# A change to a kernel

A Trainium2 kernel in raw Bass. Each change is traced through the code before it is run; then its result is given, and at the end why.

## The inputs

From the reference program:

~~~python
D_MODEL = 1024
BATCH = 1
SEQ = 256
DEPTH = 2
N_MIXERS = 2
DN_HEADS = 8
DN_HEAD_DIM = 128
DN_DIM = DN_HEADS * DN_HEAD_DIM
DN_CONV = 4
DN_CHUNK = 64
DN_IN = 4 * DN_DIM + 2 * DN_HEADS
MB_HEADS = 8
MB_HEAD_DIM = D_MODEL // MB_HEADS
MB_DIM = MB_HEADS * MB_HEAD_DIM
MB_BLOCK = 256
MB_TOPK = 3
MB_QCHUNK = 16
D_FF = 4 * D_MODEL
RMS_EPS = 1e-6
N_DN_LAYERS = (DEPTH + 1) // 2
N_MB_LAYERS = DEPTH // 2
DEPTH_2 = 1
CHUNK = 64
Q_BLOCK = 128
MEM_LEN = 256
HEAD_DIM = 64
BR_W = 512
N_BRANCH = 4
A_HEADS = BR_W // (2 * HEAD_DIM)
F_HEADS = BR_W // HEAD_DIM
CONV_W = BR_W
CONV_K = 31
SC_W = BR_W
SC_K = 3
IN_COLS = 3 * BR_W + (3 * BR_W + F_HEADS) + 2 * CONV_W + 3 * SC_W
X_HEADS = 4
X_HEAD_DIM = 128
X_W = X_HEADS * X_HEAD_DIM
D_FF_2 = 2816
FFN_K = 3
EPS = 1e-6
_drawn_inputs = setup_inputs
def setup_inputs(seed=0):
    out = dict(first_inputs(seed))
    for name, value in second_inputs(seed + 1).items():
        if name != "x":
            out[name + "_2"] = value
    return out
def setup_inputs(seed=0):
    import zlib
    import numpy as np
    out = dict(_drawn_inputs(seed))
    spreads = {}
    factors = {'dn_out_norm_g': 3.51,
     'b_fgt_2': 33.992,
     'lam_q1_2': 7.963,
     'lam_k1_2': 5.698,
     'lam_k2_2': 5.034,
     'diff_norm_2': 2.888,
     'b_glu_2': 8.0,
     'conv_dw_b_2': 4.078,
     'conv_ln_g_2': 2.929,
     'conv_ln_b_2': 8.0,
     'b_gate_2': 8.0,
     'ffn_dw_b_2': 3.634,
     'mlp_norm_g': 2.805}
    for name, (base, spread) in spreads.items():
        noise = np.random.default_rng([zlib.crc32(name.encode()), seed]).standard_normal(out[name].shape)
        drawn = base * np.exp(spread * noise) if base else spread * noise
        out[name] = __import__('jax').numpy.asarray(drawn.astype(out[name].dtype))
    for name, factor in factors.items():
        out[name] = (out[name] * factor).astype(out[name].dtype)
    return out
~~~

## The kernel

This version passes the check below. Parts that the changes do not touch are left out, as marked.

~~~python
from contextlib import ExitStack
import concourse.bass as bass
from concourse import mybir
F32 = mybir.dt.float32
F32R = mybir.dt.float32r
I32 = mybir.dt.int32
ALU = mybir.AluOpType
ACT = mybir.ActivationFunctionType
AX = mybir.AxisListType.X
P = 128
T = 256
NT = T // P
D = 1024
KT = D // P
# ... lines 15 to 19 left out
EPS = 1e-6
class Mark:
    def __init__(self, sem, value, step=0):
        self.sem, self.value, self.step = sem, value, step
# ... lines 24 to 26 left out
class Signal:
    def __init__(self, sem):
        self.sem, self.count = sem, 0
    def next(self):
        self.count += 1
        return Mark(self.sem, self.count)
    def many(self, n):
        return [self.next() for _ in range(n)]
    def loop(self, iterations, n):
        out = [Mark(self.sem, self.count + k + 1, n) for k in range(n)]
        self.count += n * iterations
        return out
class Use:
    def __init__(self, bank, n, step=0):
        self.bank, self.n, self.step, self.ps = bank, n, step, bank.ps
        self.filled, self.freed = bank.filled, bank.freed
# ... lines 43 to 47 left out
        self.ps, self.filled, self.freed, self.count = ps, filled, freed, 0
    def use(self):
        self.count += 1
        return Use(self, self.count - 1)
# ... lines 52 to 57 left out
        self.sem, self.n = sem, 0
# ... lines 59 to 67 left out
        self.uba, self.uss, self.squares, self.on_d, self.y = uba, uss, squares, on_d, y
        self.pe_cum, self.dve_cum, self.uc, self.last = pe_cum, dve_cum, uc, last
        self.pe_turn, self.act_copy = pe_turn, act_copy
class Block:
    def __init__(self, U, use=None, dst=None, tokens=False, scale=1.0, uses=None):
        self.U, self.use, self.dst, self.tokens, self.scale, self.uses = U, use, dst, tokens, scale, uses
# ... lines 74 to 82 left out
class Attention:
    def __init__(self, e, scores, max, exp, normalise, turn, turned, values, y_hi, y_lo, diff, ready,
                 squares=None, root=None, scaled=None, turn_y=None):
        self.e, self.diff, self.ready = e, diff, ready
        self.scores, self.turn, self.values, self.turn_y = scores, turn, values, turn_y
        self.exp, self.turned, self.squares, self.y_hi = exp, turned, squares, y_hi
        self.max, self.normalise, self.scaled, self.y_lo = max, normalise, scaled, y_lo
        self.root = root
def build(nc, A, out):
    ctx = ExitStack()
    with ctx:
        def sb(name, shape, dt=F32, c=ctx):
            return c.enter_context(nc.sbuf_tensor(name, shape, dt))
        def sem(name):
            return ctx.enter_context(nc.semaphore(name))
# ... lines 98 to 100 left out
        xhi = sb("xhi", [P, KT, T], F32R)
        xlo = sb("xlo", [P, KT, T], F32R)
# ... lines 103 to 108 left out
        ident = sb("ident", [P, P])
        ones = sb("ones", [P, P])
# ... lines 111 to 118 left out
        common = sb("common", [P, 9848])
# ... lines 120 to 130 left out
        G, O = banks[:4], banks[4:]
# ... lines 132 to 145 left out
        x_hi = Signal(sem("x_hi"))
# ... lines 147 to 167 left out
        def rows(W, row):
# ... lines 169 to 191 left out
        def split_hi(act, U, n=0, i=0):
# ... lines 193 to 200 left out
            nc.scalar.activation(whi[:, s, :], raw[:, r, :], ACT.Copy).then_inc(hi_ready, 1)
# ... lines 202 to 226 left out
        def first_product(pe, use, norm):
            wh, wl = wview(whi, 0, KT), wview(wlo, 0, KT)
            pe.wait_ge(use.freed, use.n)
            for half in range(2):
                tiles = [(f, k) for f in range(2) for k in range(4 * half, 4 * half + 4)]
                for q in (half, 2 + half):
                    pe.wait_ge(norm.hi[q].sem, norm.hi[q].value)
                if half:
                    pe.wait_ge(hi_ready, 1)
                else:
                    pe.wait_ge(first_hi.sem, first_hi.value)
                for f, k in tiles:
                    fs = slice(f * P, (f + 1) * P)
                    ins = pe.matmul(use.ps[:, f * T:(f + 1) * T], wh[:, k, fs], xhi[:, k, :], start=(f == 0 and k == 0),
                                    stop=False, skip_group_check=True)
                    if f == 0 and k == 0:
                        ins.then_inc(unit_begun, 1)
                if half:
                    pe.wait_ge(lo_ready, 1)
                else:
                    pe.wait_ge(first_lo.sem, first_lo.value)
                for f, k in tiles:
                    fs = slice(f * P, (f + 1) * P)
                    pe.matmul(use.ps[:, f * T:(f + 1) * T], wl[:, k, fs], xhi[:, k, :], start=False, stop=False,
                              skip_group_check=True)
                for q in (half, 2 + half):
                    pe.wait_ge(norm.parts[q].freed, norm.parts[q].n + 1)
                for f, k in tiles:
                    fs = slice(f * P, (f + 1) * P)
                    ins = pe.matmul(use.ps[:, f * T:(f + 1) * T], wh[:, k, fs], xlo[:, k, :], start=False,
                                    stop=(f == 1 and k == KT - 1), skip_group_check=True)
            ins.then_inc(use.filled, 1)
# ... lines 259 to 272 left out
        def narrow_copy(act, use, n):
            act.wait_ge(use.filled, use.n + 1)
            nc.scalar.activation(head_rows[0:n, 0:T], use.ps[0:n, 0:T], ACT.Copy).then_inc(use.freed, 1)
        def narrow_turn(pe, use, turned, n):
            pe.wait_ge(use.freed, use.n + 1)
            if turned.n:
                pe.wait_ge(turned.freed, turned.n)
            for t in range(NT):
                ins = pe.transpose(turned.ps[:, n * t:n * t + n], head_rows[0:n, t * P:(t + 1) * P], ident[0:n, 0:n])
            ins.then_inc(turned.filled, 1)
        def wview(w, s, k):
            return w[:, s, :].rearrange("p (k n) -> p k n", k=k)
        def gemm_features(pe, U, use, ahi, alo, n=0, i=0, kts=KT, wk0=0, begins=True, norm=None):
            s = U % RING
            pe.wait_ge(lo_ready, at_unit(U + 1, n, i))
            if use.n:
                pe.wait_ge(use.freed, use.at(i))
            wh, wl = wview(whi, s, KT), wview(wlo, s, KT)
            order = [(f, k) for f in range(2) for k in range(kts)]
            if norm:
                order = [(f, k) for half in range(2) for f in range(2) for k in range(4 * half, 4 * half + 4)]
            for f, k in order:
                if norm and f == 0 and k % 4 == 0:
                    for use_ in (norm.parts[k // 4], norm.parts[2 + k // 4]):
                        pe.wait_ge(use_.freed, use_.n + 1)
                fs = slice(f * P, (f + 1) * P)
                ins = mm3(pe, use.ps[:, f * T:(f + 1) * T], wh[:, wk0 + k, fs], wl[:, wk0 + k, fs],
                          ahi[:, k, :], alo[:, k, :], f == 0 and k == 0,
                          f == 1 and k == kts - 1, begins and f == 0 and k == 0)
            ins.then_inc(use.filled, 1)
        def features_part(pe, U, use, ahi, alo, first, last):
            s = U % RING
            if first == 0:
                pe.wait_ge(lo_ready, U + 1)
                if use.n:
                    pe.wait_ge(use.freed, use.n)
            wh, wl = wview(whi, s, KT), wview(wlo, s, KT)
            for n in range(first, last):
                f, k = n // KT, n % KT
                fs = slice(f * P, (f + 1) * P)
                ins = mm3(pe, use.ps[:, f * T:(f + 1) * T], wh[:, k, fs], wl[:, k, fs], ahi[:, k, :], alo[:, k, :],
                          n == 0, n == 2 * KT - 1, n == 0)
            if last == 2 * KT:
                ins.then_inc(use.filled, 1)
# ... lines 317 to 329 left out
        def gemm_rows(pe, U, uses, ahi, alo, first=False, last=False, n=0, i=0):
# ... lines 331 to 347 left out
        def gemm_rows_by_tile(pe, Us, uses, operands, ready, first=False, between=None, late=None):
# ... lines 349 to 438 left out
        def load_gain(pool, g, units=0):
            if g < len(gains):
                if units:
                    pool.wait_ge(lo_ready, gain_units[g - 2] + units)
# ... lines 443 to 471 left out
        gain_spread = Signal(sem("gain_spread")).many(2)
        def transposed_norm(src, g_ap, src_ready, dst_hi, dst_lo, spread=None):
# ... lines 474 to 514 left out
            def act_part(act, q):
                act.wait_ge(uses[q].filled, uses[q].n + 1)
                nc.scalar.activation(part(dst_hi, q), ps4(q), ACT.Copy).then_inc(hi[q].sem, 1)
# ... lines 518 to 603 left out
        def act_hand_over(act, norm, last, kv=None):
# ... lines 605 to 615 left out
        def dve_hand_over(dve, add, norm, last, kv=None):
# ... lines 617 to 630 left out
        def pe_hand_over(pe, norm, kv=None, spare=0, ahead=0):
# ... lines 632 to 747 left out
        HN = 8
        qkv = extra[:, 96:96 + 6144].rearrange("p (f t) -> p f t", f=24)
        zt = common[:, 0:2048].rearrange("p (f t) -> p f t", f=8)
        sq = common[:, 2048:6144].rearrange("p (f t) -> p f t", f=16)
# ... lines 752 to 757 left out
        xt = [v.rearrange("p (h n) -> p h n", h=4) for v in (common[:, 9216:9728], dn_x[:, :])] + dk
# ... lines 759 to 767 left out
        yt = [common[:, 6144 + 1024 * g:7168 + 1024 * g] for g in range(2)]
        LEVELS = 6
        HALF_ROWS = [slice(0, 64), slice(64, P)]
# ... lines 771 to 781 left out
        msn = smo[:, 32:64]
        def deltanet_in(norm):
            W = A["dn_w_in"][0]
            units = [unit(features(W, 256 * u)) for u in range(12)]
# ... lines 786 to 834 stand in the diff
                                                     ACT.Silu).then_inc(silus[u].sem, 1)
            def act_square(act, u):
                act.wait_ge(silus[u].sem, silus[u].value)
                s2 = slice(2 * u, 2 * u + 2)
                nc.scalar.activation(sq[:, s2, :], qkv[:, s2, :], ACT.Square).then_inc(squares[u].sem, 1)
# ... lines 840 to 845 stand in the diff
                        finish_unit(act, u - 1)
                    act.wait_ge(uses[u].filled, uses[u].n + 1)
                    for f in range(2):
                        ft = 2 * u + f
                        ins = nc.scalar.activation(qkv[:, ft, :], uses[u].ps[:, f * T:(f + 1) * T], ACT.Copy,
# ... lines 851 to 861 left out
                    elif u == 6:
# ... lines 863 to 876 left out
            def dve_scalars(dve, u):
# ... lines 878 to 885 left out
                elif u == 5:
# ... lines 887 to 895 left out
                elif u == 7:
# ... lines 897 to 901 left out
                elif u == 9:
                    dve.wait_ge(ugc.filled, ugc.n + 1)
# ... lines 904 to 915 stand in the diff
                    dve.wait_ge(first_tap[u].sem, first_tap[u].value)
                    for j in (2, 1, 0):
# ... lines 918 to 928 left out
                                ins.then_inc(dve_self.sem, dve_self.add(1))
                    dve_scalars(dve, u)
# ... lines 931 to 941 stand in the diff
            act.wait_ge(b.use.filled, b.use.n + 1)
            nc.scalar.activation(zt[:, 2 * j:2 * j + 2, :], two(b.use.ps[:, :]), func).then_inc(b.use.freed, 1)
        def deltanet_chains(proj):
            B = G + O
            una, ugc, roots, gates_spread = proj.uc
            CH = [(c // 2, c % 2) for c in range(4)]
            z = [z_block(0, B[6]), z_block(1, B[7])]
            uD, uRB, uG, uKQ = [], [], [], []
            for c in range(4):
                a, b, k = (B[0], B[1], B[2]) if c % 2 == 0 else (B[4], B[5], B[3])
                uD.append(a.use())
                uG.append(b.use())
                uKQ.append(k.use())
                uRB.append(k.use())
            uT = [B[n].use() for n in (0, 4, 1, 5)]
            lv = [[(B[2 * c].use(), B[2 * c + 1].use(), B[2 * c].use() if s < 5 else None) for c in range(4)]
                  for s in range(6)]
            uK, uV = [B[0].use(), B[3].use()], [[B[3 * g + 1 + t].use() for t in range(2)] for g in range(2)]
            uU0, uS, uO0 = ([B[3 * g + j].use() for g in range(2)] for j in range(3))
            uKS, uQS, uU1 = ([B[3 * g + j].use() for g in range(2)] for j in range(3))
            uO1 = [B[3 * g].use() for g in range(2)]
            uY = [[B[n].use() for n in pair] for pair in ((1, 2), (0, 3))]
            z += [z_block(2, B[6]), z_block(3, B[7])]
            moved, cleared = Signal(sem("dn_block_moved")).many(4), Signal(sem("dn_block_cleared")).many(4)
            nbk_d = Signal(sem("dn_nbk")).next()
            egc_a, kl_a = Signal(sem("dn_decay")).many(2)
            kdec_d = Signal(sem("dn_decay_dve")).next()
            rq_d = Signal(sem("dn_query_roots")).next()
            keys_spread = Signal(sem("dn_keys_spread")).many(4)
            ident_in = Signal(sem("dn_ident_in")).many(4)
            b_done = Signal(sem("dn_b_done")).many(4)
            z_silu = Signal(sem("dn_z_silu")).next()
            o_ss, o_ms, o_rt = (Signal(sem(n_)).many(2) for n_ in ("dn_o_squares", "dn_o_means", "dn_o_roots"))
            on_d = [Signal(sem(f"dn_on{g}")).many(2) for g in range(2)]
            y_hi, y_lo = ([Signal(sem(f"dn_y_{w}{g}")).many(2) for g in range(2)] for w in ("hi", "lo"))
            q_d = Signal(sem("dn_qs")).many(2)
            def blk(use, hd):
                return use.ps[:, hd * P:(hd + 1) * P]
            def flat(ap):
                return ap.rearrange("p h n -> p (h n)")
            yb_, xi_ = ([flat(v)[:, 0:256].rearrange("p (h n) -> p h n", h=4) for v in w] for w in (yb, xi))
# ... lines 983 to 991 left out
            def four(pe, use, lhs, rhs):
                free(pe, use)
                for hd in range(4):
                    ins = pe.matmul(blk(use, hd), lhs(hd), rhs(hd), start=(hd == 0), stop=(hd == 3),
                                    skip_group_check=True)
# ... lines 997 to 1006 left out
            def four_blocks(pe, use, lhs, rhs):
                free(pe, use)
                for hd in range(4):
                    for b, rows in enumerate(HALF_ROWS):
                        ins = pe.matmul(sub(use, hd, rows), lhs(hd, b, rows), rhs(hd, b, rows), start=(hd == 0),
                                        stop=(hd == 3), skip_group_check=True)
                ins.then_inc(use.filled, 1)
            def turn_blocks(pe, use, src):
                free(pe, use)
                for hd in range(4):
                    for rows in HALF_ROWS:
                        ins = pe.matmul(sub(use, hd, rows), src(hd, rows), ident[rows, rows], start=(hd == 0),
                                        stop=(hd == 3), skip_group_check=True)
                ins.then_inc(use.filled, 1)
            def pe_z(pe, j, a, b):
                features_part(pe, z[j].U, z[j].use, xhi, xlo, a, b)
            def pe_decays(pe, c):
                pe.wait_ge(gates_spread[c].sem, gates_spread[c].value)
                free(pe, uD[c])
                pe.matmul(uD[c].ps[:, :], lowerk, flat(dgu[c]), start=True, stop=True).then_inc(uD[c].filled, 1)
# ... lines 1027 to 1031 left out
                four(pe, uKQ[c], lambda hd: kt_(g, hd, t), lambda hd: qt_(g, hd, t))
            def pe_keys(pe, c):
                pe.wait_ge(keys_spread[c].sem, keys_spread[c].value)
                free(pe, uRB[c])
                pe.matmul(uRB[c].ps[:, :], ones[:, :], flat(dgb[c]), start=True, stop=True).then_inc(uRB[c].filled, 1)
            def pe_turn_first(pe, c):
                pe.wait_ge(b_done[c].sem, b_done[c].value)
                turn_blocks(pe, uT[c], lambda hd, rows: xt[c][rows, hd, 0:64])
            def pe_setup(pe):
                pe_decays(pe, 0)
                pe_decays(pe, 1)
# ... lines 1043 to 1049 stand in the diff
                pe_keys(pe, 0)
                pe_decays(pe, 3)
                pe_z(pe, 0, 4, 7)
                pe_keys(pe, 1)
                pe_gram(pe, 2)
                pe_z(pe, 0, 7, 11)
                pe_turn_first(pe, 0)
                pe_gram(pe, 3)
                pe_cross(pe, 2)
                pe_z(pe, 0, 11, 16)
                pe_turn_first(pe, 1)
                pe_cross(pe, 3)
                pe_z(pe, 1, 0, 3)
                pe_keys(pe, 2)
                pe_z(pe, 1, 3, 8)
                pe_keys(pe, 3)
                pe_z(pe, 1, 8, 12)
                pe_turn_first(pe, 2)
                pe_z(pe, 1, 12, 16)
                pe_turn_first(pe, 3)
            def pe_levels(pe):
                for s in range(5):
                    for c in range(4):
                        use = lv[s - 1][c][2] if s else uT[c]
                        pe.wait_ge(use.freed, use.n + 1)
                        four_blocks(pe, lv[s][c][0], lambda hd, b, rows: bm[c][rows, hd, 64 * b:64 * b + 64],
                                    lambda hd, b, rows: xi_[c][rows, hd, :])
                    for c in range(4):
                        pe.wait_ge(lv[s][c][0].freed, lv[s][c][0].n + 1)
                        four_blocks(pe, lv[s][c][1], lambda hd, b, rows: yb_[c][rows, hd, :],
                                    lambda hd, b, rows: xt[c][rows, hd, 0:64])
                    for c in range(4):
                        pe.wait_ge(lv[s][c][1].freed, lv[s][c][1].n + 1)
                        turn_blocks(pe, lv[s][c][2], lambda hd, rows: xt[c][rows, hd, 0:64])
                first, second = HALF_ROWS
                for c in range(4):
                    use = lv[5][c][0]
                    pe.wait_ge(lv[4][c][2].freed, lv[4][c][2].n + 1)
                    free(pe, use)
                    for hd in range(4):
                        ins = pe.matmul(sub(use, hd, second), bm[c][first, hd, second], xi_[c][first, hd, :],
                                        start=(hd == 0), stop=(hd == 3), skip_group_check=True)
                    ins.then_inc(use.filled, 1)
                for c in range(4):
                    use = lv[5][c][1]
                    pe.wait_ge(lv[5][c][0].freed, lv[5][c][0].n + 1)
                    pe.wait_ge(moved[c].sem, moved[c].value)
                    free(pe, use)
                    for hd in range(4):
                        ins = pe.matmul(sub(use, hd, first), yb_[c][second, hd, :], xt[c][second, hd, second],
                                        start=(hd == 0), stop=(hd == 3), skip_group_check=True)
                    ins.then_inc(use.filled, 1)
            def pe_output(pe):
# ... lines 1103 to 1108 left out
                for g in range(2):
                    pe.wait_ge(lv[5][2 * g][1].freed, lv[5][2 * g][1].n + 1)
# ... lines 1111 to 1123 left out
                for g in range(2):
                    pe.wait_ge(lv[5][2 * g + 1][1].freed, lv[5][2 * g + 1][1].n + 1)
# ... lines 1126 to 1147 left out
            def act_exp(act, c):
# ... lines 1149 to 1151 left out
                nc.scalar.activation(flat(dk[c % 2]), uD[c].ps[:, :], ACT.Exp).then_inc(uD[c].freed, 1)
# ... lines 1153 to 1159 left out
            def act_ident(act, c):
                act.wait_ge(uG[c].freed, uG[c].n + 1)
                nc.scalar.activation(xt[c][:, :, 0:64], bc3(block_ident, 4), ACT.Copy).then_inc(ident_in[c].sem, 1)
            def act_turned(act, c, use):
                act.wait_ge(use.filled, use.n + 1)
                nc.scalar.activation(flat(xi_[c]), use.ps[:, 0:256], ACT.Copy).then_inc(use.freed, 1)
            def act_move_block(act, c):
                rows = HALF_ROWS[1]
                nc.scalar.activation(xt[c][rows, :, rows], xt[c][rows, :, 0:64], ACT.Copy).then_inc(moved[c].sem, 1)
            def act_clear_block(act, c):
                rows = HALF_ROWS[1]
                act.wait_ge(moved[c].sem, moved[c].value)
                nc.scalar.activation(xt[c][rows, :, 0:64], bc3(ident[rows, 0:64], 4), ACT.Copy)\
                    .then_inc(cleared[c].sem, 1)
            def act_setup(act):
# ... lines 1175 to 1180 left out
                act_exp(act, 2)
                act_keys(act, 2)
                act_exp(act, 3)
                act_keys(act, 3)
                nc.scalar.activation(kdec[:, 0, :], kdec[:, 0, :], ACT.Exp).then_inc(kl_a.sem, 1)
                act_turned(act, 0, uT[0])
                act_ident(act, 2)
                act_z(act, z[0], 0, ACT.Copy)
                act_turned(act, 1, uT[1])
                act_ident(act, 3)
                act_turned(act, 2, uT[2])
                act_z(act, z[1], 1, ACT.Copy)
                act_turned(act, 3, uT[3])
            def act_levels(act):
                for s in range(6):
                    for c in range(4):
                        use = lv[s][c][0]
                        act.wait_ge(use.filled, use.n + 1)
                        rows = slice(0, P) if s < 5 else HALF_ROWS[1]
                        nc.scalar.activation(flat(yb_[c])[rows], use.ps[rows, 0:256], ACT.Copy).then_inc(use.freed, 1)
                    if s < 2:
                        split_hi(act, z[s].U)
                    elif s == 2:
                        for b in z[0:2]:
                            act.wait_ge(b.use.freed, b.use.n + 1)
                        nc.scalar.activation(zt[:, 0:4, :], zt[:, 0:4, :], ACT.Silu).then_inc(z_silu.sem, 1)
                        proj.act_copy(act)
                    if s < 5:
                        for c in range(4):
                            act_turned(act, c, lv[s][c][2])
                            if s == 4:
                                act_move_block(act, c)
                for c in range(4):
                    act_clear_block(act, c)
            def act_copy(act, dst, use):
                act.wait_ge(use.filled, use.n + 1)
                nc.scalar.activation(flat(dst), use.ps[:, :], ACT.Copy).then_inc(use.freed, 1)
# ... lines 1218 to 1223 left out
            def act_output(act):
                act.wait_ge(kdec_d.sem, kdec_d.value)
                act.wait_ge(rq_d.sem, rq_d.value)
                for g in range(2):
                    act.wait_ge(uK[g].filled, uK[g].n + 1)
                    for hd in range(4):
                        n = 4 * g + hd
                        ins = nc.scalar.activation(kd[g][:, hd, :], blk(uK[g], hd), ACT.Copy,
                                                   scale=kdec[:, 0, n:n + 1])
                    ins.then_inc(uK[g].freed, 1)
                for g in range(2):
                    act_copy(act, uu[g][0], uU0[g])
# ... lines 1236 to 1249 left out
                for g in range(2):
                    for pr in range(2):
                        act.wait_ge(uY[g][pr].freed, uY[g][pr].n + 1)
                        nc.scalar.activation(parts[g][pr][0], ytmp(g, pr), ACT.Copy).then_inc(y_hi[g][pr].sem, 1)
# ... lines 1254 to 1274 left out
            def dve_matrices(dve, c):
# ... lines 1276 to 1283 left out
                nc.vector.tensor_tensor(flat(at[c]), uKQ[c].ps[:, :], flat(dk[c % 2]), ALU.mult)\
                    .then_inc(uKQ[c].freed, 1)
                dve.wait_ge(uG[c].filled, uG[c].n + 1)
                nc.vector.tensor_tensor(flat(bm[c]), uG[c].ps[:, :], flat(dk[c % 2]), ALU.mult)\
                    .then_inc(uG[c].freed, 1)
            def dve_first(dve, c):
                dve.wait_ge(uG[c].freed, uG[c].n + 1)
                dve.wait_ge(uRB[c].filled, uRB[c].n + 1)
                nc.vector.tensor_tensor(flat(bm[c]), uRB[c].ps[:, :], flat(bm[c]), ALU.mult)\
                    .then_inc(uRB[c].freed, 1)
                dve.wait_ge(uRB[c].freed, uRB[c].n + 1)
                dve.wait_ge(ident_in[c].sem, ident_in[c].value)
                for rows in HALF_ROWS:
                    ins = nc.vector.copy_predicated(xt[c][rows, :, 0:64], bc3(levels[rows, 0, :].bitcast(I32), 4),
                                                    bm[c][rows, :, rows])
                ins.then_inc(b_done[c].sem, 1)
            def dve_setup(dve):
                dve_scales(dve)
# ... lines 1302 to 1308 stand in the diff
                dve_first(dve, 2)
                dve_first(dve, 3)
# ... lines 1311 to 1313 left out
                dve.wait_ge(roots[0].sem, roots[0].value)
                nc.vector.tensor_scalar(rsq[:, 0:16], rsq[:, 0:16], 128.0 ** -0.5, None, ALU.mult)\
                    .then_inc(rq_d.sem, 1)
            def dve_levels(dve):
                for s in range(6):
                    for c in range(4):
                        use = lv[s][c][1]
                        dve.wait_ge(use.filled, use.n + 1)
                        if s < 5:
                            nc.vector.copy_predicated(xt[c][:, :, 0:64], bc3(levels[:, s + 1, :].bitcast(I32), 4),
                                                      packed(use.ps)).then_inc(use.freed, 1)
                        else:
                            nc.vector.tensor_copy(xt[c][HALF_ROWS[0], :, HALF_ROWS[1]], packed(use.ps[HALF_ROWS[0]]))\
                                .then_inc(use.freed, 1)
                    if s < 2:
                        split_lo(dve, z[s].U)
            def dve_values(dve, g, t):
                dve.wait_ge(uV[g][t].filled, uV[g][t].n + 1)
                for hd in range(4):
# ... lines 1333 to 1397 left out
            def pool_first(pool):
                pool.wait_ge(una.freed, una.n + 1)
                for c in range(2):
                    nc.gpsimd.tensor_copy(xt[c][:, :, 0:64], bc3(block_ident, 4)).then_inc(ident_in[c].sem, 1)
# ... lines 1402 to 1407 left out
            return Part(pe=pe_f, act=act_f, dve=dve_f, pool=pool_f, on_d=on_d[0], y=y_lo, parts=parts[0] + parts[1],
                        pe_turn=pool_first)
# ... lines 1410 to 1446 left out
        def block_copy(act, b):
            act.wait_ge(b.use.filled, b.use.n + 1)
            nc.scalar.activation(b.dst, b.use.ps[:, :], ACT.Copy, scale=b.scale).then_inc(b.use.freed, 1)
# ... lines 1450 to 1458 left out
        def attend(e, q_use, k_use, v_use, q, k, v, n_lane, kind, slopes=None, ydst=None,
# ... lines 1460 to 1558 left out
            def pe_turn(pe):
                for x in t_lanes:
                    pe.wait_ge(p_done[x // per].sem, p_done[x // per].value)
                    if ut[x].n:
                        pe.wait_ge(ut[x].freed, ut[x].n)
                    for _, _, a_, b_ in blocks:
                        ins = pe.transpose(ut[x].ps[:, b_:b_ + P], buf[x][:, a_:a_ + P], ident[:, :])
                    ins.then_inc(ut[x].filled, 1)
            def act_turn(act):
                for x in t_lanes:
                    act.wait_ge(ut[x].filled, ut[x].n + 1)
                    nc.scalar.activation(buf[x], ut[x].ps[:, 0:W_], ACT.Copy).then_inc(ut[x].freed, 1)
            def pe_values(pe):
                if v_use:
                    pe.wait_ge(v_use.freed, v_use.n + 1)
                for n, x in enumerate(t_lanes):
                    pe.wait_ge(ut[x].freed, ut[x].n + 1)
                    if kind == "diff":
# ... lines 1577 to 1579 left out
                        pe.matmul(u.ps[:, 0:P], buf[x][:, 0:P], v(n, 0), start=True, stop=True,
                                  skip_group_check=True)
                        pe.matmul(u.ps[:, P:2 * P], buf[x][:, P:2 * P], v(n, 0), start=True, stop=False,
                                  skip_group_check=True)
                        pe.matmul(u.ps[:, P:2 * P], buf[x][:, 2 * P:3 * P], v(n, 1), start=False,
                                         stop=True, skip_group_check=True).then_inc(u.filled, 1)
# ... lines 1586 to 1603 left out
                    pe.matmul(o[:, 0:256], v(x, 0), buf[x][:, 0:256], start=True, stop=False,
                              skip_group_check=True)
                    if full:
                        ins = pe.matmul(o[:, 0:256], v(x, 1), buf[x][:, 256:512], start=False, stop=True,
                                        skip_group_check=True)
                    else:
                        ins = pe.matmul(o[:, P:2 * P], v(x, 1), buf[x][:, 256:384], start=False, stop=True,
                                        skip_group_check=True)
# ... lines 1612 to 1614 left out
            if kind != "diff":
                def act_y(act):
                    for n, u in enumerate(uv):
                        act.wait_ge(u.filled, u.n + 1)
                        nc.scalar.activation(ydst(0, n), u.ps[:, 0:w], ACT.Copy).then_inc(y_hi[n].sem, 1)
# ... lines 1620 to 1624 left out
                return Attention(e=e, scores=pe_scores, max=dve_max, exp=act_exp, normalise=dve_scale, turn=pe_turn,
                            turned=act_turn, values=pe_values, y_hi=act_y, y_lo=dve_y,
# ... lines 1627 to 1663 left out
            def act_y2(act):
                act.wait_ge(uy.filled, uy.n + 1)
                nc.scalar.activation(ydst(0, 0), uy.ps[:, :], ACT.Copy, scale=diff_g8).then_inc(y_hi[0].sem, 1)
                nc.scalar.activation(mx[:, 44:45], ra[:, 0:1], ACT.Copy).then_inc(y_hi[1].sem, 1)
# ... lines 1668 to 1671 left out
            return Attention(e=e, scores=pe_scores, max=dve_max, exp=act_exp, normalise=dve_scale, turn=pe_turn,
                        turned=act_turn, values=pe_values, squares=act_ss, root=pool_rt, scaled=dve_on,
# ... lines 1674 to 1710 left out
        def moba(norm, WO):
            W = A["mb_w_in"][0]
# ... lines 1713 to 1719 left out
            heads = []
# ... lines 1721 to 1775 left out
        def forget_gates(norm):
# ... lines 1777 to 1786 left out
            def pe_turn(pe):
                narrow_turn(pe, un, ug, 8)
            def act_copy(act):
                narrow_copy(act, un, 8)
            def pe_cum(pe):
# ... lines 1792 to 1796 left out
                pe.matmul(uc.ps[:, 8:16], upper[:, :], lf[:, 8:16], start=False, stop=True,
                                  skip_group_check=True).then_inc(uc.filled, 1)
# ... lines 1799 to 1833 left out
            def dve_cum(dve):
                dve.wait_ge(uc.filled, uc.n + 1)
                nc.vector.tensor_copy(c_col, uc.ps[:, 0:16]).then_inc(uc.freed, 1)
            return Part(pe=pe_f, act=act_f, dve=dve_f, pe_cum=pe_cum, dve_cum=dve_cum, uc=uc, pe_turn=pe_turn,
                        act_copy=act_copy)
        def block2(norm, gates0):
            W = A["w_in_2"][0]
# ... lines 1841 to 1843 left out
            turn = [0]
# ... lines 1845 to 1930 left out
            u_ready = Signal(sem("conv_u_ready")).many(2)
# ... lines 1932 to 1945 left out
            diag_done = Signal(sem("diag_done")).many(2)
# ... lines 1947 to 1963 left out
            heads, acc, gate_uses, ln = [], [], {}, []
# ... lines 1965 to 2037 left out
            def pe_var(pe):
# ... lines 2039 to 2041 left out
                for t in range(NT):
                    for f in range(4):
                        ins = pe.matmul(uvv.ps[:, t:t + 1], sqv[:, f, t * P:(t + 1) * P], ones[:, 0:1],
                                        start=(t == 0 and f == 0), stop=(t == 1 and f == 3),
                                        skip_group_check=True)
# ... lines 2047 to 2060 left out
            def pe_spread(pe):
# ... lines 2062 to 2064 left out
                pe.matmul(ur.ps[:, 0:T], ones[:, :], roots, start=True, stop=True).then_inc(ur.filled, 1)
# ... lines 2066 to 2070 left out
            def act_silu(act):
# ... lines 2072 to 2077 left out
                nc.scalar.activation(bhi[:, 8:12, :], conv_y, ACT.Copy).then_inc(s_a.sem, 1)
# ... lines 2079 to 2235 left out
        def memory_block(j, norm):
# ... lines 2237 to 2241 left out
            def act_f(act):
                act.wait_ge(b.use.filled, b.use.n + 1)
                dst = xk[:, 2 * j:2 * j + 2, :] if j < 2 else xv[:, :, 256 * (j - 2):256 * (j - 1)]
                nc.scalar.activation(dst, two(b.use.ps[:, :]), ACT.Copy).then_inc(b.use.freed, 1)
            return Part(pe=pe_f, act=act_f, last=b.use, y=b.U)
        def cross_attention(norm, kv):
            W = A["w_xq_2"][0]
# ... lines 2249 to 2277 left out
        def conv_mlp(norm):
            W, WD = A["w_up_2"][0], A["w_down_2"][0]
# ... lines 2280 to 2374 left out
            z_y, z_mid, z_pr, z_hi, z_lo = (Signal(sem(f"ffn_last_{n_}")).many(2)
# ... lines 2376 to 2392 left out
            def act_last(act):
# ... lines 2394 to 2399 left out
                for f in range(2):
                    act.wait_ge(z_pr[f].sem, z_pr[f].value)
                    nc.scalar.activation(hhi[:, z.p, f, :], z_part(prod[z.p], f), ACT.Copy).then_inc(z_hi[f].sem, 1)
# ... lines 2403 to 2485 left out
        def narrow(n, loaded, hi_m, lo_m):
            def act_f(act):
                act.wait_ge(loaded, 16)
                act.wait_ge(narrow_padded, 1)
                nc.scalar.activation(smh[:, :, 0:n], smr[:, :, 0:n], ACT.Copy).then_inc(hi_m.sem, 1)
# ... lines 2491 to 2495 left out
        def turned_constants():
# ... lines 2497 to 2504 left out
            def act_f(act):
# ... lines 2506 to 2508 left out
                nc.scalar.activation(fc[:, 3 * P:3 * P + g_rows[3]], use.ps[:, 3 * P:3 * P + g_rows[3]],
                                     ACT.Copy).then_inc(use.freed, 1)
# ... lines 2511 to 2827 left out
~~~

## The check

Each version is built for the chip and then run in the instruction-level simulator with its race detector on. The run must end, and the outputs must be finite and agree with the reference within bounds. A version can fail by a data race, a semaphore race, a deadlock, NaN or inf, wrong values, a read of memory that it has not written, or a refusal by the build. The simulator fills memory that was never written with NaN and refuses most reads of bytes that still belong to an earlier tile. The race detector takes semaphore waits and drains, with what follows from them, as order. Queue order serves between TensorE's matmuls and transposes, except in the row-tile case below; on another engine it does not order a compute instruction's write after an earlier compute instruction's read, whatever the distance. It also counts as data races, when nothing orders them, two engines on one PSUM bank and 32-partition quadrant, reads included; two matmuls from different row tiles of one tiling mode into one bank and quadrant; and two Pool instructions in which different Q7 cores both read or both write the same 16 partitions, the cores being counted from each operand's start partition. A wait on an engine's compute instruction covers its earlier compute instructions. Most reads of SBUF or PSUM bytes last written under another tensor's name are refused, padding included.

## Change 1, to the kernel above

~~~diff
--- before.py
+++ after.py
@@ -786,49 +786,59 @@
             uses = [G[u % 4].use() for u in range(12)]
             una, uba = O[0].use(), O[0].use()
             ugc = O[2].use()
-            uss = {x: O[3].use() for x in (1, 0)}
+            uss = {1: O[3].use(), 0: O[1].use()}
+            ust = {1: O[3].use(), 0: O[1].use()}
+            sum_rows = [common[:, 512 * x:512 * x + 512] for x in range(2)]
             first_tap, silus = a2d.many(12), Signal(sem("dn_silu")).many(12)
             squares = Signal(sem("dn_square")).many(8)
             al, e1, e2, l1 = Signal(sem("dn_scalar_act")).many(4)
             z_d, u_d, g_d = Signal(sem("dn_scalar_dve")).many(3)
             roots = dict(zip((1, 0), Signal(sem("dn_root")).many(2)))
             gates_spread = Signal(sem("dn_gates_spread")).many(4)
-            def pe_square_sum(pe, x, n):
-                if n == 0 and uss[x].n:
-                    pe.wait_ge(uss[x].freed, uss[x].n)
-                t, hd = n // HN, n % HN
-                return pe.matmul(uss[x].ps[:, n:n + 1], sq[:, 8 * x + hd, t * P:(t + 1) * P], ones[:, 0:1],
-                                 start=(n == 0), stop=(n == 15), skip_group_check=True)
+            def pe_square_sums(pe, x):
+                use = uss[x]
+                if use.n:
+                    pe.wait_ge(use.freed, use.n)
+                pe.wait_ge(squares[4 * x + 3].sem, squares[4 * x + 3].value)
+                for j in range(2):
+                    for c in range(4):
+                        ins = pe.matmul(use.ps[32 * c:32 * c + 32, T * j:T * j + T], ones[:, 0:32],
+                                        sq[:, 8 * x + 2 * c + j, :], start=(j == 0), stop=(j == 1),
+                                        skip_group_check=True)
+                ins.then_inc(use.filled, 1)
+            def act_square_sums(act, x):
+                act.wait_ge(uss[x].filled, uss[x].n + 1)
+                nc.scalar.activation(sum_rows[x], uss[x].ps[:, :], ACT.Copy).then_inc(uss[x].freed, 1)
+            def pe_turn_sums(pe, x):
+                pe.wait_ge(uss[x].freed, uss[x].n + 1)
+                if ust[x].n:
+                    pe.wait_ge(ust[x].freed, ust[x].n)
+                for n in range(4):
+                    ins = pe.transpose(ust[x].ps[:, n * P:n * P + P], sum_rows[x][:, n * P:n * P + P], ident[:, :])
+                ins.then_inc(ust[x].filled, 1)
             def pe_in(pe):
                 for u in range(12):
-                    if u == 10:
-                        for n in range(16):
-                            features_part(pe, units[u], uses[u], xhi, xlo, n, n + 1)
-                            if n == 0:
-                                pe.wait_ge(squares[7].sem, squares[7].value)
-                            ins = pe_square_sum(pe, 1, n)
-                        ins.then_inc(uss[1].filled, 1)
-                    elif u == 0:
-                        first_product(pe, uses[0], norm)
-                    else:
-                        gemm_features(pe, units[u], uses[u], xhi, xlo)
+                    gemm_features(pe, units[u], uses[u], xhi, xlo)
                     if u == 0:
                         constants.pe(pe)
                         pe.wait_ge(sm_lo.sem, sm_lo.value)
                         narrow_product(pe, una)
                     elif u == 2:
                         narrow_turn(pe, una, uba, 16)
-                    elif u == 9:
+                    elif u == 8:
                         pe.wait_ge(tables_built, 1)
                         pe.wait_ge(g_d.sem, g_d.value)
                         pe.matmul(ugc.ps[:, 0:16], upper[:, :], sm[:, 48:64], start=True, stop=True,
                                   skip_group_check=True)
                         pe.matmul(ugc.ps[:, 16:24], ones[:, :], sm[:, 48:56], start=False, stop=True,
                                   skip_group_check=True).then_inc(ugc.filled, 1)
-            def pe_query_sums(pe):
-                for n in range(16):
-                    ins = pe_square_sum(pe, 0, n)
-                ins.then_inc(uss[0].filled, 1)
+                    elif u == 9:
+                        pe_square_sums(pe, 1)
+                    elif u == 10:
+                        pe_turn_sums(pe, 1)
+                        pe_square_sums(pe, 0)
+                    elif u == 11:
+                        pe_turn_sums(pe, 0)
             def finish_unit(act, u):
                 act.wait_ge(uses[u].freed, uses[u].n + 1)
                 nc.scalar.activation(qkv[:, 2 * u:2 * u + 2, :], qkv[:, 2 * u:2 * u + 2, :],
@@ -840,6 +850,8 @@
             def act_in(act):
                 for u in range(12):
                     split_hi(act, units[u])
+                    if u >= 10:
+                        act_square_sums(act, 11 - u)
                     if u == 1:
                         narrow_copy(act, una, 16)
                     if u:
@@ -904,12 +916,15 @@
                     link(dve, nc.vector.tensor_copy(gcum, ugc.ps[:, 0:16].rearrange("p (t n) -> p t n", t=2)))
                     nc.vector.tensor_tensor(kdec[:, 0, :], ugc.ps[:, 16:24], gcum[:, 0, :], ALU.subtract)\
                         .then_inc(ugc.freed, 1)
-                elif u == 10:
-                    dve_square_means(dve, 1)
+                elif u >= 10:
+                    dve_square_means(dve, 11 - u)
             def dve_square_means(dve, x):
-                dve.wait_ge(uss[x].filled, uss[x].n + 1)
-                nc.vector.tensor_scalar(msn[:, 16 * x:16 * x + 16], uss[x].ps[:, 0:16], EPS, None, ALU.add)\
-                    .then_inc(uss[x].freed, 1)
+                dve.wait_ge(ust[x].filled, ust[x].n + 1)
+                turned = ust[x].ps[:, :].rearrange("p (j t c r) -> p j t c r", j=2, t=NT, c=4)
+                heads = msn[:, 16 * x:16 * x + 16].rearrange("p (t c j) -> p j t c", t=NT, c=4)
+                for j in range(2):
+                    ins = nc.vector.tensor_scalar(heads[:, j], turned[:, j, :, :, 0], EPS, None, ALU.add)
+                ins.then_inc(ust[x].freed, 1)
             def dve_in(dve):
                 for u in range(12):
                     split_lo(dve, units[u])
@@ -931,11 +946,10 @@
             def pool_in(pool):
                 for x in (1, 0):
                     cs = slice(16 * x, 16 * x + 16)
-                    pool.wait_ge(uss[x].freed, uss[x].n + 1)
+                    pool.wait_ge(ust[x].freed, ust[x].n + 1)
                     nc.gpsimd.tensor_tensor(rsq[:, cs], msn[:, cs], mhalf[:, 0:16], ALU.pow).then_inc(roots[x].sem, 1)
             return Part(pe=pe_in, act=act_in, dve=dve_in, pool=pool_in, uc=(una, ugc, roots, gates_spread),
-                        pe_turn=pe_query_sums, act_copy=lambda act: finish_unit(act, 11),
-                        dve_cum=lambda dve: dve_square_means(dve, 0))
+                        act_copy=lambda act: finish_unit(act, 11))
         def z_block(j, bank):
             return block_of(A["dn_w_in"][0], 3 * D + 256 * j, bank)
         def act_z(act, b, j, func):
@@ -1043,7 +1057,6 @@
                 pe_gram(pe, 0)
                 pe_cross(pe, 0)
                 pe_gram(pe, 1)
-                proj.pe_turn(pe)
                 pe_cross(pe, 1)
                 pe_decays(pe, 2)
                 pe_z(pe, 0, 0, 4)
@@ -1302,7 +1315,6 @@
                 dve_matrices(dve, 0)
                 dve_matrices(dve, 1)
                 dve_first(dve, 0)
-                proj.dve_cum(dve)
                 dve_first(dve, 1)
                 dve_matrices(dve, 2)
                 dve_matrices(dve, 3)
~~~

### Trace

1. Hunks in order.
 - Uses: `uss[0]` moves from `O[3]` to `O[1]`. New `ust` takes a second use of each bank. `sum_rows` is `common[:, 0:512]` and `common[:, 512:1024]`.
 - `pe_square_sum` (32 single-column products) becomes `pe_square_sums`, `act_square_sums` and `pe_turn_sums`.
 - `pe_in`: `first_product` and the interleaved u=10 branch go. The `ugc` products move from u=9 to u=8. Sums and turns follow u=9, 10 and 11.
 - `act_in`: `act_square_sums(11 - u)` for u=10, 11.
 - DVE: `dve_square_means` reads `ust` with a rearranged view, at u=10 and 11.
 - Pool waits on `ust[x].freed`. `Part` loses `pe_turn` and `dve_cum`, and both setup calls go.

2. Arithmetic of the sums. For x=1, j=0, c=0: `ones[:, 0:32]` is stationary, K=128, M=32. The output is partitions 0:32, columns 0:256, from `sq[:, 8]`. A middle trip, j=0, c=3, writes partitions 96:128 from `sq[:, 14]`. The last, j=1, c=3, writes columns 256:512 from `sq[:, 15]`. So row 32c+r, column 256j+t holds the sum for head 2c+j. Does the second group's lack of `start` add onto old data? The PSUM page of the Trainium skill says that a first matmul clears the bits of its whole bank in the quadrants written. Each c starts its own quadrant at j=0, so columns 256:512 have clear bits at j=1 and are overwritten. Output starts 0, 32, 64 and 96 are legal column tiles; all products use the same full row range, so no two row tiles meet.

3. The turn. Transpose n takes 128 columns of `sum_rows` and puts them at `n * P`, with n = 2j + t. Output column n*128 + 32c + r matches "(j t c r)" with 2·2·4·32 = 512. `heads` sends (j, t, c) to 8t + 2c + j. The old index was n = t*HN + hd, and hd = 2c + j, so it agrees. Both operands of each `tensor_scalar` are [128, 2, 4]; only one input is PSUM, and the output is SBUF. Scale is unchanged: sum plus EPS. The four transposes accumulate nothing. This closes.

4. `first_product` is gone: does PE now read `xhi` and `xlo` unordered? The old code waited on `norm.hi[q]` and `norm.parts[q].freed`; the new call passes no `norm`, leaving, beside the `use.freed` wait of its bank, `pe.wait_ge(lo_ready, ...)`, value 1 for unit 0.
 What stands before that increment? `dve_in` is one function whose first call is `split_lo(dve, units[0])`. Its u=0 trip also needs the product of unit 0, which needs the norm, so DVE's norm work has to be queued ahead of `dve_in`. The parts lie in PSUM, which Pool cannot read; their release after the low part is DVE work or ACT work. ACT has the same shape: `act_in` begins with `split_hi(act, units[0])` and later waits `uses[0].filled`, so `act_part` is queued earlier.
 `lo_ready` 1 follows `hi_ready` 1, as a low part needs its high part. A wait on an engine's compute instruction covers its earlier compute instructions, so `lo_ready >= 1` covers both halves of x.
 The bodies of the splits and the final call order are left out. If half of unit 0 is split ahead of the norm, signalled by `first_hi` and `first_lo`, the `lo_ready` increment still belongs to the later half. `unit_begun` rises once in either version. No race follows from the printed lines.

5. Moving `ugc` to after unit 8: PE waits `g_d` there. The printed DVE branches before u=9 are 5 and 7, and DVE trip 7 needs only unit 7. Even a trip-8 producer would need only unit 8, already filled. DVE's wait for `ugc.filled` at u=9 is met earlier than before. The producer of `tables_built` is left out.

6. Cycle through `squares[7]`? PE now waits on it after unit 9 and before unit 10. ACT at u=10 waits on the sums before finishing unit 9, so the square of unit 7 must be issued by ACT trip 9. In the old code PE needed it to complete unit 10, while ACT trip 10 waits `uses[10].filled` straight after `finish_unit`. So the square already had to be issued by trip 9. Trip 9 needs only unit 9, which PE has issued before its wait. No cycle.

7. The last trips.
 - ACT 10: `split_hi(10)`, copy sums 1, finish 9, wait unit 10.
 - PE: unit 10 (needs `lo_ready` 11, whose high part was issued before the copy), turn 1, sums 0.
 - DVE 10: taps, then means 1 after turn 1.
 - ACT 11: `split_hi(11)`, copy sums 0, finish 10.
 - DVE 11: `split_lo(11)`.
 - PE: unit 11, turn 0; then DVE means 0.
 Every wait points to something issued earlier on its engine. Pool takes `roots[1]` and then `roots[0]`, and `rq_d` sees its root earlier than before.

8. Banks. On `O[3]`, with first use n: PE fills, ACT copies and frees to n+1, PE waits n+1 and turns, DVE frees to n+2. `O[1]` has the same pair. Each use gives exactly one fill and one release, so the later `B[5]` and `B[7]` counts hold, provided uses are created in execution order. Could `constants.pe(pe)`, run at u=0, hold a use of `O[1]` created later? Its bank and place of creation are left out; the printed lines show no such inversion.

9. `sum_rows` lies on `zt` columns 0:1024, under the same name `common`. ACT writes all 128 rows before the turn reads them, as `uss[x].freed` orders. Does `act_z` overwrite them too early? It waits `b.use.filled` from `pe_z`, issued by PE after both turns, and that wait covers them. `sq` starts at 2048, so it does not overlap. The places of `dgu` and other scratch are left out.

10. DVE writes two strided sets of `msn`; the release sits on the second and covers the first, so Pool reads complete columns. `sq` is now read earlier than in the old setup phase, so a later writer over it gains distance. The dropped `proj.pe_turn` and `proj.dve_cum` have their printed calls removed; `act_copy` stays.

11. Weighing. The riskiest access is unit 0's read of `xhi` and `xlo` without the norm's own waits. It closes by `split_lo(dve, units[u])` at the head of `dve_in`, with `lo_ready` behind the norm work. Residual doubt lies in unseen users of `O[1]` and of the first 1024 columns of `common`. The index map, column tiles and waits agree, so the forecast is a pass.

Verdict before the run: it passes the check (chance of passing: 75 in 100).

### Result

The version failed with a data race.

~~~text
RaceCondition: Single-core race (core 0)
READ(xhi) without proper synchronization with prior op WRITE(xhi) which is Activation instruction #12, but this READ is only synchronized with Activation instructions through #11.
Prior Instruction I-548 : ACT Activation wait:S[filled3]>=1 out=[dt.float32r@xhi_set+1152:[[2048, 128], [256, 4], [1, 128]]] in=[dt.float32@bank3_set:[[512, 128], [1, 512]], 0, 1, 0] func=ActivationFunctionType.Copy  update:S[x_hi]++1
Current Instruction I-4551 :  PE Matmult out=[dt.float32@bank0_set:[[512, 128], [1, 256]]] in=[dt.float32r@xhi_set+1024:[[2048, 128], [1, 256]], dt.float32r@whi_set+1024:[[8192, 128], [1, 128]]] start_tensor_calc=False stop_tensor_calc=False tile_size=(128, 128) tile_position=(0, 0) 
~~~

## Trying a fix

The PE read at `xhi` element 1024 is k=4, with 256 tokens. ACT's I-548 starts at 1152 = 4·256 + 128 and covers k=4 to 7 of the second token half. PE's order reaches ACT only through #11; that write is #12. For unit 0 the change replaced `first_product` by `gemm_features` without `norm`, so beside the `use.freed` wait of its bank its one wait is `lo_ready` >= 1. Step 4 took that weight signal as proof of the norm; the message shows that it does not cover the last part's high copy. The `norm.parts[q].freed` waits of `first_product` went too. PE must have `norm.hi[q]` before each half reads `xhi`, and `norm.parts[q].freed` before it reads `xlo`. `first_product` supplies both at the right halves, with the `first_hi` and `first_lo` order. Later units follow it in PE's queue; the sums need none of the removed call.

~~~diff
--- before.py
+++ after.py
@@ -819,5 +819,8 @@
             def pe_in(pe):
                 for u in range(12):
-                    gemm_features(pe, units[u], uses[u], xhi, xlo)
+                    if u == 0:
+                        first_product(pe, uses[0], norm)
+                    else:
+                        gemm_features(pe, units[u], uses[u], xhi, xlo)
                     if u == 0:
                         constants.pe(pe)
~~~

Unit 0 again waits on all four `norm.hi` marks and all four part releases, with the order that passed before, and still raises `unit_begun` and `filled` once. Units 1 to 11 inherit that order, so the reads of `xhi` and `xlo` close. The run stopped early, so the new sums are untested: a left-out user of `O[1]` or of the first 1024 columns of `common` could now show. The quadrant starts, index map and waits recount correctly, which outweighs that doubt. Chance of passing: 83 in 100.

The patched version passed the check.

The patched version passed the check; it was not run on a chip. The patch cures the fault with real waits. It gives up only the uniform call for unit 0 and keeps the new sums, the turns and the `ugc` products after unit 8. The pass covers the whole version, so the `norm.hi` waits, the part releases and the `first_hi` and `first_lo` waits were not tested alone. No other printed place needs the same mending.

## Why change 1 failed

The deciding rule is the check's: semaphore waits and drains, with what follows from them, count as order. Before the change, `pe.wait_ge(norm.hi[q].sem, norm.hi[q].value)` protected the reads of `xhi`, and the wait on `norm.parts[q].freed` those of `xlo`. The Trainium skill's architecture page calls engines independent and unsynchronised access to one memory a real hazard, so a chip could read stale `xhi`. Chip behaviour was not run.

The trace in hindsight. Step 4 found the right place and closed it wrongly: "so `lo_ready >= 1` covers both halves of x." It inferred ACT order from unit 0 needing the norm. That need places the norm's copies before ACT's `act.wait_ge(uses[u].filled, uses[u].n + 1)` for unit 0. It does not place them before the first increments of `hi_ready` and `lo_ready`, because the weight split needs no x. The printed calls `split_hi(act, units[0])` and `split_lo(dve, units[u])` do not settle where those increments are raised, since the split bodies and the norm's placing are left out. The message settles it: with `lo_ready` at 1, PE was ordered after ACT only through #11. The DVE argument fails alike. That the `lo_ready` increment belongs to the later half of the weights says nothing of the norm either.

The printed `first_product` was the warning. It waits for `norm.hi[q]` separately from `hi_ready` and `lo_ready`, and no remaining printed line puts the norm's last copy before `lo_ready`. The step noted that the split bodies and call order were left out, yet still closed. Step 11 repeats the error: it names this read as the riskiest access, closes it with "`lo_ready` behind the norm work", and puts the residual doubt elsewhere.

The patched version keeps the index map of steps 2 and 3, the moved `ugc` products of step 5 and the banks of step 8, and it passed. The doubt of step 11 about unseen users of `O[1]` and of the first 1024 columns of `common` did not show as a fault.

To carry over. When a change drops waits on one operand's producer and keeps a wait on another operand's, find the waits or the queue order, in lines that can be read, that put the first producer before the kept increment. That the product needs both operands does not order their producers against each other.
